# A change to a kernel

A Trainium2 kernel in raw Bass. Each change is traced through the code before it is run; then its result is given, and at the end why.

## The inputs

From the reference program:

~~~python
D_MODEL = 1024
BATCH = 1
SEQ = 256
DEPTH = 2
D_FF = 2816
GDN_HEADS = 8
GDN_DK = 128
GDN_DV = 128
CONV_K = 4
CHUNK = 64
MLA_HEADS = 8
Q_LORA = 384
KV_LORA = 256
QK_NOPE = 128
QK_ROPE = 64
V_HEAD = 128
ROPE_THETA = 10000.0
Q_BLOCK = 128
EPS = 1e-6
N_MOD = 9
GDN_QK = GDN_HEADS * GDN_DK
GDN_V = GDN_HEADS * GDN_DV
GDN_CONV_C = 2 * GDN_QK + GDN_V
MLA_QK = QK_NOPE + QK_ROPE
IN_SIZES = (GDN_CONV_C, GDN_V, GDN_HEADS, GDN_HEADS, Q_LORA, KV_LORA, QK_ROPE, D_MODEL, D_MODEL)
N_IN = GDN_CONV_C + GDN_V + 2 * GDN_HEADS + Q_LORA + KV_LORA + QK_ROPE + 2 * D_MODEL
GRID_W = 64
CTX_LEN = 256
N_MIXERS = 3
SSD_D_INNER = 2 * D_MODEL
SSD_HEAD_DIM = 64
SSD_N_HEADS = SSD_D_INNER // SSD_HEAD_DIM
SSD_N_GROUPS = 4
SSD_D_STATE = 128
SSD_CONV_W = 5
SSD_CHUNK = 128
SSD_GN = SSD_N_GROUPS * SSD_D_STATE
SSD_CONV_DIM = SSD_D_INNER + 2 * SSD_GN
SSD_IN_DIM = SSD_D_INNER + SSD_CONV_DIM + 2 * SSD_N_HEADS
POOL_WINDOWS = (2, 4, 8, 16)
POOL_GROUPS = 4
HY_ORDER = 2
def setup_inputs(seed=0):
    out = dict(first_inputs(seed))
    for name, value in second_inputs(seed + 1).items():
        if name != "x":
            out[name + "_2"] = value
    return out
def setup_inputs(seed=0):
    import zlib
    import numpy as np
    out = dict(_drawn_inputs(seed))
    spreads = {}
    factors = {'ada_b': 2.724,
     'mla_q_lat_gain': 8.0,
     'mla_kv_lat_gain': 4.514,
     'mla_q_norm': 8.0,
     'mla_k_norm': 8.0,
     'ctx_2': 3.927,
     'c_ctx_2': 3.368,
     'ssd_conv_b_2': 8.0,
     'ssd_d_2': 6.351,
     'ssd_norm_g_2': 13.66,
     'pool_b_2': 33.154,
     'pool_scale_2': 7.406}
    for name, (base, spread) in spreads.items():
        noise = np.random.default_rng([zlib.crc32(name.encode()), seed]).standard_normal(out[name].shape)
        drawn = base * np.exp(spread * noise) if base else spread * noise
        out[name] = __import__('jax').numpy.asarray(drawn.astype(out[name].dtype))
    for name, factor in factors.items():
        out[name] = (out[name] * factor).astype(out[name].dtype)
    return out
~~~

## The kernel

This version passes the check below. Parts that the changes do not touch are left out, as marked.

~~~python
import math
from contextlib import ExitStack
import numpy as np
import concourse.bass as bass
from concourse import mybir
from concourse.alu_op_type import AluOpType as ALU
ACT = mybir.ActivationFunctionType
F32, F32R, I32 = mybir.dt.float32, mybir.dt.float32r, mybir.dt.int32
AX = mybir.AxisListType
P = 128
T = 256
D = 1024
KD = D // P
FT = 2816 // P
EPS = 1e-6
N_MOD = 9
DEPTH = 2
UNIT = 8
SLOTS = 8
AHEAD = 4
# ... lines 21 to 24 left out
HEADS = 8
GROUP = 4
LEVELS = 5
HALF = P // 2
# ... lines 29 to 32 left out
SH = 32
ROWS = 2 * SH
N_X, N_BC = 16, 4
SW_RING = 6
Z_BANKS = (4, 7)
TINY = 1.0e-30
Q_TILES, K_TILES = 8, 8
LAT_Q, LAT_KV = 3, 2
ROPE = 64
# ... lines 42 to 73 left out
def constants():
# ... lines 75 to 81 left out
    row, col = i[:, None] % HALF, np.arange(HALF)[None, :]
# ... lines 83 to 103 left out
    for b in range(2):
        half = (i // ROPE == b).astype(np.float32)
# ... lines 106 to 115 left out
        rows, cols = box(T // GRID_W, w), box(GRID_W, w)
# ... lines 117 to 119 left out
def tiles(w):
    k, m = w.shape
    return w.reshape(k // P, P, m // P, P).transpose(0, 2, 1, 3)
def by_tile(w):
    return tiles(w).transpose(1, 2, 0, 3)
# ... lines 125 to 134 left out
    for at, v in parts:
        c[at : at + v.shape[0], 0] = v
    return c
def first_mix_units(w_in, q_up, kv_up, branch_a, branch_b, w_out):
    at = np.cumsum([0, 3072, 1024, 8, 8, 384, 256, 64, 1024, 1024])
# ... lines 140 to 152 left out
    out.append(by_row(kv[:, :, P:].reshape(256, -1)))
    gate_b, branch_a, branch_b = by_tile(gate_b), by_tile(branch_a), by_tile(branch_b)
    kinds = dict(a=branch_a, b=branch_b, g=gate_b)
    gates = np.stack([kinds[kind][m] for kind, m in GATE_UNITS])
    out += [by_tile(gate_a), gates, by_tile(w_out)]
    return out
GATE_UNITS = [("g", 0), ("g", 1)]
for _m in range(KD):
    GATE_UNITS += [("a", _m), ("b", _m)] + ([("g", _m + 2)] if _m + 2 < KD else [])
def ssd_in_units(w_in, context):
    xbc = w_in[:, 2048:5120][:, : (20 if context else 24) * P]
    dt = np.concatenate([w_in[:, 5120:5184], np.zeros((D, P - 64), np.float32)], 1)
# ... lines 165 to 172 stand in the diff
def ada_tiles(w):
    return w.T.reshape(-1, P, D)
class Stage:
    def __init__(self, kind, block, layer, n=0, on_ctx=False, n_conv=0, vec=0, n_vec=3, ada0=0, ada_n=0,
                 gate_add=0.0, gate_scale=None, what=None, ada_units=ADA_UNITS, late_gate=False):
# ... lines 178 to 196 left out
        at, n = PAR2[name]
        return p.par2[:, self.layer, at : at + n]
    def at(self, name):
        return self.base.get(name, 0)
# ... lines 201 to 205 left out
def signals(st):
# ... lines 207 to 231 left out
    if kind == "attn":
        n = dict(head_rinv=8, head_normed=8, masked=8, scored=8, weighed=8, weights_out=8, weights_turned=8, ob_out=8,
                 mixed=8, max_ready=8, exped=8, den_ready=8, gate_act=KD)
    if kind == "gates":
        n = dict(gate_act=KD, y_step=16, o_split=2, o_rounded=2, y_split=3, y_rounded=3, y_ready=8, x_ready=8)
    if kind == "ssd_in":
        k = st.n_conv
        n = dict(sturned=10 if st.on_ctx else 8, sturn_out=10 if st.on_ctx else 8, cols_done=1, cols_ready=1)
        n |= dict(xw_ready=16, state_sum=8, state_out=8) if st.on_ctx else dict(tables_rounded=1, cb_done=4, cb_out=4)
        n |= dict(proj_out=k + 1, conv_step=3 * k, conv_done=k, act_done=k, conv_pad=4,
                 gate_fn=5 if st.on_ctx else 6, dt_step=6 if st.on_ctx else 7, dt_ready=1 if st.on_ctx else 2)
    if kind == "mix":
# ... lines 244 to 250 stand in the diff
    if kind == "final":
        n = dict(sq_ready=SQ_STEPS if st.gathered else KD - 1, last_sq=1, sum_done=1, norm_step=1, root_ready=1, rinv_ready=1, y_normed=8)
    if st.ada_n:
        n |= dict(ada_summed=st.ada_n)
        if kind != "head":
            n |= dict(c_row_full=16, c_row_ready=1)
    if st.late_gate:
        n |= dict(mod_prep=2)
    return n
def plan_of(stages):
    base, unit, tile = {}, 0, 0
    for st in stages:
        st.base = dict(base)
        st.unit0 = unit
# ... lines 265 to 269 left out
class Program:
    def __init__(self, nc, ctx, stages, dram):
        self.nc, self.stages, self.dram = nc, stages, dram
# ... lines 273 to 301 left out
        self.mod_g = sb("mod_g", [P, 3, KD])
        self.row_parts = self.over("row_parts", 0, [P, T], F32R)
        self.cos = sb("cos", [P, T])
        self.sin = sb("sin", [P, T])
        self.neg_r = self.over("neg_r", 0, [P, 2, P], F32R)
        self.rows = sb("rows", [P, T])
        self.rows2 = self.rinv
        self.soft = sb("soft", [P, T])
# ... lines 310 to 343 left out
        self.rinv16 = self.soft
# ... lines 345 to 361 left out
        self.sz_sums = self.tmp[:, 4:8]
        self.sz_part = self.sin[:]
        self.sw = self.over("sw", 65536, [P, SW_RING, 3 * P])
        self.gy_hi = self.over("gy_hi", 16384, [P, 16, T], F32R)
# ... lines 366 to 371 stand in the diff
        self.p_hi = self.over("p_hi", 32768, [P, KD, T], F32R)
        self.p_lo = self.over("p_lo", 40960, [P, KD, T], F32R)
        self.head_row = self.over("head_row", 8192, [P, D])
        self.positions = self.tmp[:, 4].bitcast(I32)
# ... lines 376 to 383 left out
        self.psum = ctx.enter_context(nc.psum_tensor("psum", [P, 8, 512], F32))
        self.sem = {}
# ... lines 386 to 399 left out
    def c(self, name):
        at, n = CONST[name]
        return self.const[:, at : at + n]
    def pick(self, name, t):
        at = CONST[name][0]
        return self.const[:, at + 15 - t : at + 31 - t]
    def sxbc(self, t):
        return self.xl[:, t] if t < 16 else self.bc[:, t - 16]
# ... lines 408 to 425 left out
def split_hi(p, act, s, g=0):
    if isinstance(g, int):
        s, g = s + 8 * g, 0
        if s >= p.n_units:
            return
    slot, turn = s % SLOTS, s // SLOTS
    act.wait_ge(p.sem[f"raw_full_{slot}"], g * 16 + (turn + 1) * 16)
    p.nc.scalar.activation(
        p.w_hi[:, slot].rearrange("p k m -> p (k m)"), p.raw[:, slot], ACT.Copy
    ).then_inc(p.sem["hi_ready"], 1)
def split_lo(p, dve, s, g=0):
    if isinstance(g, int):
        s, g = s + 8 * g, 0
        if s >= p.n_units:
            return
    slot = s % SLOTS
    dve.wait_ge(p.sem["hi_ready"], g * 8 + (s + 1))
    p.nc.vector.tensor_tensor(
        p.w_lo[:, slot].rearrange("p k m -> p (k m)"), p.raw[:, slot],
        p.w_hi[:, slot].rearrange("p k m -> p (k m)").bitcast(F32), ALU.subtract,
    ).then_inc(p.sem["lo_ready"], 1)
def load_units(p, sp, late):
    w = p.dram["stream"]
    def load(g, c):
        if not isinstance(g, int) or g > 0:
            sp.wait_ge(p.sem["unit_done"], g * SLOTS + (c - SLOTS + 1))
        sp.dma_start(p.raw[:, c], w[g * SLOTS + c]).then_inc(p.sem[f"raw_full_{c}"], 16)
# ... lines 453 to 464 left out
def three_pass(p, out, slot, k, hi, lo, start, stop, skip=False):
    mm = p.nc.tensor.matmul
    mm(out, p.w_hi[:, slot, k], hi, start=start, stop=False, skip_group_check=skip)
    mm(out, p.w_lo[:, slot, k], hi, start=False, stop=False, skip_group_check=skip)
    return mm(out, p.w_hi[:, slot, k], lo, start=False, stop=stop, skip_group_check=skip)
def first_pair(p, pe, st, outs):
    a, u0, mm = st.at, st.unit0, p.nc.tensor.matmul
    one_bank = len(outs) == 1
    halves = [outs[0][:, 0:T], outs[0][:, T : 2 * T]] if one_bank else outs
    for b, out in enumerate(halves):
        pe.wait_ge(p.sem["lo_ready"], u0 + b + 1)
# ... lines 476 to 482 left out
    for b, out in enumerate(halves):
# ... lines 484 to 488 left out
        ins.then_inc(p.sem["unit_done"], 1)
# ... lines 490 to 527 left out
def prep_vector(p, dve, st):
# ... lines 529 to 540 left out
    if st.n_vec == 3:
        v.tensor_scalar(p.mod_g[:, n], mod[:, 2], st.gate_add, st.gate_scale[n], ALU.add, ALU.mult).then_inc(
            p.sem["mod_prep"], 1)
    dve.wait_ge(p.sem["mod_prep"], prep + st.n_vec)
def late_gate(p, dve, st):
    v, n, done = p.nc.vector, st.n, st.at("mod_prep")
    at = (3 * n + 2) * KD
# ... lines 548 to 551 left out
    dve.wait_ge(p.sem["mod_prep"], done + 1)
    v.tensor_scalar(p.mod_g[:, n], p.mod[:, 3 * n + 2], st.gate_add, st.gate_scale[n], ALU.add, ALU.mult).then_inc(
        p.sem["mod_prep"], 1)
    dve.wait_ge(p.sem["mod_prep"], done + 2)
def norm_gpsimd(p, pool, st):
    a, x, mult = st.at, st.x(p), ALU.mult
# ... lines 558 to 564 left out
    for m in range(KD - 1):
        if a("x_ready"):
            pool.wait_ge(p.sem["x_ready"], a("x_ready") - KD + m + 1)
# ... lines 568 to 574 left out
def last_square(p, dve, st):
# ... lines 576 to 582 left out
    if a("x_ready"):
        dve.wait_ge(p.sem["x_ready"], a("x_ready"))
    p.nc.vector.tensor_tensor(p.tmp[:, m], x[:, m], x[:, m], ALU.mult).then_inc(p.sem["last_sq"], 1)
def norm_tensor(p, pe, st):
    a, mm, ones = st.at, p.nc.tensor.matmul, p.c("ones")[:, 0:1]
# ... lines 588 to 602 left out
        ins = mm(p.psum[:, 3, c * P : c * P + P], p.root[:, c : c + 1].to_broadcast([P, P]), p.c("ident"),
                 start=True, stop=True)
    ins.then_inc(p.sem["rinv_ready"], 1)
def root_scalar(p, act, st):
    p.nc.scalar.activation(p.table[:], p.c("eps"), ACT.Sqrt)
    act.wait_ge(p.sem["sum_done"], st.at("sum_done") + 1)
    p.nc.scalar.activation(p.mean[:], p.psum[:, 2, 0:2], ACT.Sqrt, bias=p.c("eps"), scale=1.0 / D).then_inc(
        p.sem["root_ready"], 1)
def root_vector(p, dve, st):
    dve.wait_ge(p.sem["root_ready"], st.at("root_ready") + 1)
    p.nc.vector.reciprocal(p.root[:], p.mean[:]).then_inc(p.sem["norm_step"], 1)
# ... lines 614 to 659 left out
def ffn_tensor(p, pe, st):
    a, u0 = st.at, st.unit0
    def up(g, c):
        for b in range(2):
# ... lines 664 to 666 left out
            pe.wait_ge(p.sem["lo_ready"], g * 8 + (s + 1))
# ... lines 668 to 670 left out
            ins.then_inc(p.sem["unit_done"], 1)
# ... lines 672 to 679 left out
    for m in range(KD):
        if m >= 4:
            pe.wait_ge(p.sem["x_ready"], a("x_ready") + m - 3)
        for k in range(FT):
            unit, chunk = divmod(m * FT + k, UNIT)
            s = u0 + 2 * FT + unit
            if chunk == 0:
                pe.wait_ge(p.sem["lo_ready"], s + 1)
# ... lines 688 to 691 left out
            if chunk == UNIT - 1:
                ins.then_inc(p.sem["unit_done"], 1)
def ffn_scalar(p, act, st):
    a, u0, nc = st.at, st.unit0, p.nc
# ... lines 696 to 701 left out
    for t in range(FT):
# ... lines 703 to 705 left out
        act.wait_ge(p.sem["unit_done"], u0 + 2 * t + 2)
# ... lines 707 to 717 left out
def ffn_vector(p, dve, st):
    a, u0, nc, x = st.at, st.unit0, p.nc, st.x(p)
# ... lines 720 to 724 left out
    for t in range(FT):
# ... lines 726 to 728 left out
        dve.wait_ge(p.sem["unit_done"], u0 + 2 * t + 2)
# ... lines 730 to 744 left out
    for j in range(FT):
# ... lines 746 to 748 left out
        for m, end in enumerate(ends):
            if j == min(end + 1, FT - 1):
# ... lines 751 to 753 left out
                dve.wait_ge(p.sem["unit_done"], u0 + 2 * FT + end + 1)
                nc.vector.scalar_tensor_tensor(
                    x[:, m], p.psum[:, 4 + m % 4, 0:T], p.mod_g[:, st.n, m : m + 1], x[:, m], ALU.mult, ALU.add
                ).then_inc(p.sem["x_ready"], 1)
# ... lines 758 to 760 left out
def project_tensor(p, pe, st):
    a, u0, nc = st.at, st.unit0, p.nc
    def one(g, c):
        if not isinstance(g, int) or 8 * g + c >= 4:
            pe.wait_ge(p.sem["proj_out"], g * 8 + (a("proj_out") + c - 3))
        pe.wait_ge(p.sem["lo_ready"], g * 8 + (u0 + c + 1))
# ... lines 767 to 769 left out
        ins.then_inc(p.sem["unit_done"], 1)
# ... lines 771 to 778 left out
                ins = nc.tensor.matmul(p.psum[0:16, 7, 0:T], p.pick("row", h), p.inv[:, h], start=h == 0, stop=h == 15)
# ... lines 780 to 797 left out
def gate_cols(p, pe, st):
    a, mm, ident = st.at, p.nc.tensor.matmul, p.c("ident")
    rows = p.rows[0 : 32 + HEADS]
# ... lines 801 to 807 left out
def length_row(p, pe, st, t):
# ... lines 809 to 812 left out
    p.nc.tensor.matmul(
        p.psum[:, LENGTH_BANKS[t % 3], 0:T], p.pick_r[:, t : t + 1].to_broadcast([P, P]), p.len_parts[:],
        start=True, stop=True).then_inc(p.sem["len_row"], 1)
def project_scalar(p, act, st):
    a, u0, nc = st.at, st.unit0, p.nc
# ... lines 818 to 824 left out
    def head(g, c):
        if c > 1 or not isinstance(g, int) or g:
            split_hi(p, act, u0 + AHEAD + c, g)
        act.wait_ge(p.sem["unit_done"], g * 8 + (u0 + c + 1))
# ... lines 829 to 833 left out
        nc.scalar.activation(p.conv_in[:, c % 4, 3 : 3 + T], raw, ACT.Copy).then_inc(
# ... lines 835 to 851 left out
            nc.scalar.activation(p.rinv[0:16], p.rinv[0:16], ACT.Sqrt).then_inc(p.sem["o_root"], 1)
            act.wait_ge(p.sem["o_root"], a("o_root") + 1)
            nc.scalar.activation(p.len_parts[0:16], p.rinv[0:16], ACT.Copy).then_inc(p.sem["o_root"], 1)
# ... lines 855 to 859 left out
        act.wait_ge(p.sem["unit_done"], u0 + t + 1)
        out, func = (p.lat[:, (t - 25) % 7], ACT.Copy) if t < 31 else (p.z[:, t - 31], ACT.Silu)
        nc.scalar.activation(out, p.psum[:, PROJ_BANKS[t % 4], 0:T], func).then_inc(p.sem["proj_out"], 1)
def gate_scalar(p, act, st):
    f, a = p.nc.scalar.activation, st.at
    ba, dt_bias = p.lat[:, 6], st.par(p, "dt_bias")[32 : 32 + HEADS]
    soft, fn = p.soft[32 : 32 + HEADS], a("gate_fn")
# ... lines 867 to 871 left out
    f(soft, soft, ACT.Exp, scale=-1.0).then_inc(p.sem["gate_fn"], 1)
    act.wait_ge(p.sem["gate_fn"], fn + 4)
    f(soft, soft, ACT.Ln, bias=1.0).then_inc(p.sem["gate_fn"], 1)
# ... lines 875 to 881 left out
        pool.wait_ge(p.sem["unit_done"], st.unit0)
# ... lines 883 to 885 left out
        pool.wait_ge(p.sem["unit_done"], st.unit0 + 1)
# ... lines 887 to 889 left out
    a, u0, nc = st.at, st.unit0, p.nc
# ... lines 891 to 918 left out
            dve.wait_ge(p.sem["o_root"], a("o_root") + 2)
# ... lines 920 to 931 left out
            dve.wait_ge(p.sem["len_row"], a("len_row") + h + 1)
# ... lines 933 to 967 left out
        i, bank = h % GROUP, ROW_BANKS[h // GROUP][h % GROUP]
# ... lines 969 to 1009 left out
        at = lambda name, per: a(name) + gq * per
# ... lines 1011 to 1058 left out
    v, rows = p.nc.vector, p.rinv[0:16]
# ... lines 1060 to 1065 left out
    dve.wait_ge(p.sem["len_row"], gdn.at("len_row") + h + 1)
# ... lines 1067 to 1070 left out
    a, v, rows = st.at, p.nc.vector, p.var[0:16]
# ... lines 1072 to 1075 left out
def lat_split(p, dve, st, first, last):
    a, v, gain, b = st.at, p.nc.vector, st.par(p, "lat_gain"), first // LAT_Q
# ... lines 1078 to 1179 left out
def row_tiles(p, pe, gdn, gq):
    for i in range(GROUP):
        h = gq * GROUP + i
        for b in range(2):
            pick = p.pick_r[:, 32 - 32 * b + h : 33 - 32 * b + h].to_broadcast([P, P])
# ... lines 1185 to 1187 left out
def gdn_tensor(p, pe, st):
    a, nc, mm = st.at, p.nc, p.nc.tensor.matmul
    ident = p.c("ident")
# ... lines 1191 to 1209 left out
        at = lambda name, per: a(name) + gq * per
# ... lines 1211 to 1299 left out
        ins = mm(p.psum[0:16, 0, 0:T], p.pick("row", t // LAT_Q), p.lat_sq[:, t], start=t == 0, stop=t == LAT_Q + LAT_KV - 1)
# ... lines 1301 to 1311 left out
        ins = p.nc.tensor.matmul(p.psum[0:16, 5, 0:T], p.pick("row", h), p.o_square(h), start=h == 0, stop=h == HEADS - 1)
# ... lines 1313 to 1315 left out
        pe.wait_ge(p.sem["o_root"], gdn.at("o_root") + 1)
# ... lines 1317 to 1320 left out
    ).then_inc(p.sem["len_row"], 1)
# ... lines 1322 to 1359 left out
    a, u0, nc, mm = st.at, st.unit0, p.nc, p.nc.tensor.matmul
# ... lines 1361 to 1386 left out
    rows = p.psum[0:16, 6, 0:T]
    for u in range(6):
        pe.wait_ge(p.sem["lo_ready"], u0 + u + 1)
        for b in range(2):
            ins = tile(2 * u + b, LAT_Q, u * UNIT + 4 * b, 0)
        ins.then_inc(p.sem["unit_done"], 1)
# ... lines 1393 to 1401 left out
        pe.wait_ge(p.sem["lo_ready"], u0 + 6 + u + 1)
        for b in range(4):
            ins = tile(12 + 4 * u + b, LAT_KV, (6 + u) * UNIT + 2 * b, LAT_Q)
        ins.then_inc(p.sem["unit_done"], 1)
# ... lines 1406 to 1415 left out
        pe.wait_ge(p.sem["lo_ready"], u0 + 8 + k + 1)
# ... lines 1417 to 1429 left out
        ins.then_inc(p.sem["unit_done"], 1)
# ... lines 1431 to 1437 left out
        ins = mm(p.psum[:, 6, T + 16 * c : T + 16 * c + 16], p.rinv16[0:16, c * P : c * P + P], p.c("ident")[0:16, 0:16],
                 start=True, stop=True)
    ins.then_inc(p.sem["cols_done"], 1)
def up_scalar(p, act, st):
    a, u0, nc, f = st.at, st.unit0, p.nc, p.nc.scalar.activation
# ... lines 1443 to 1448 left out
                f(p.rinv[0:16], p.rinv[0:16], ACT.Sqrt).then_inc(p.sem["o_root"], 1)
# ... lines 1450 to 1452 left out
        act.wait_ge(p.sem["unit_done"], u0 + (j // 2 if j < 12 else 6 + (j - 12) // 4) + 1)
# ... lines 1454 to 1456 left out
    act.wait_ge(p.sem["unit_done"], u0 + 10)
# ... lines 1458 to 1464 left out
    a, u0, nc, v = st.at, st.unit0, p.nc, p.nc.vector
# ... lines 1466 to 1501 left out
def gate_a(p, pe, attn, m):
    s = attn.unit0 + m
    pe.wait_ge(p.sem["lo_ready"], s + 1)
# ... lines 1505 to 1507 left out
        ins = three_pass(p, p.psum[:, GATE_A_BANKS[m], 0:T], s % SLOTS, k, p.h_hi[:, k], p.h_lo[:, k], k == 0, k == UNIT - 1)
    ins.then_inc(p.sem["unit_done"], 1)
def gate_a_scalar(p, act, attn, m):
    act.wait_ge(p.sem["unit_done"], attn.unit0 + m + 1)
    p.nc.scalar.activation(p.tmp[:, m], p.psum[:, GATE_A_BANKS[m], 0:T], ACT.Tanh, scale=0.5).then_inc(p.sem["gate_act"], 1)
def attn_tensor(p, pe, st):
    a, nc, mm = st.at, p.nc, p.nc.tensor.matmul
    q0, q1, both = slice(0, P), slice(P, T), slice(0, T)
    def length(h):
        mm(p.psum[:, 2 + h % 2, 0:T], p.c("ident")[0:16, HEADS + h : HEADS + h + 1].to_broadcast([16, P]),
           p.rinv16[0:16], start=True, stop=True).then_inc(p.sem["head_rinv"], 1)
# ... lines 1519 to 1545 left out
                ins = nc.tensor.transpose(p.psum[:, 6, part], p.sm[:, h % (ATTN_AHEAD + 1), part], p.c("ident"))
# ... lines 1547 to 1556 left out
def attn_vector(p, dve, st):
# ... lines 1558 to 1569 left out
    for i in range(HEADS + 1):
# ... lines 1571 to 1586 left out
        if i:
            h = i - 1
            dve.wait_ge(p.sem["exped"], a("exped") + h + 1)
            v.reciprocal(p.rden[:, h % 2], p.den[:, h % 2]).then_inc(p.sem["den_ready"], 1)
# ... lines 1591 to 1595 left out
def attn_scalar(p, act, st):
# ... lines 1597 to 1600 left out
    for i in range(HEADS + ATTN_AHEAD + 1):
# ... lines 1602 to 1612 left out
        if ATTN_AHEAD <= i < HEADS + ATTN_AHEAD:
# ... lines 1614 to 1617 left out
            f(p.pt[:, h % 2], p.psum[:, 6, 0 : 3 * P], ACT.Copy).then_inc(p.sem["weights_out"], 1)
        if i > ATTN_AHEAD:
            h = i - ATTN_AHEAD - 1
            act.wait_ge(p.sem["mixed"], a("mixed") + h + 1)
            f(p.qn[:, h], p.psum[:, 4, 0:T], ACT.Copy).then_inc(p.sem["ob_out"], 1)
LAST_GATE = GATE_UNITS.index(("g", KD - 1))
Y_PARTS = ((0, 4), (4, 7), (7, 8))
def gates_tensor(p, pe, st):
    a, u0 = st.at, st.unit0
    pe.wait_ge(p.sem["ob_out"], a("ob_out"))
    freed = []
    for n, (kind, m) in enumerate(GATE_UNITS):
# ... lines 1630 to 1633 left out
        pe.wait_ge(p.sem["lo_ready"], u0 + n + 1)
# ... lines 1635 to 1640 left out
        ins.then_inc(p.sem["unit_done"], 1)
    for m in range(KD):
        s = u0 + len(GATE_UNITS) + m
        pe.wait_ge(p.sem["lo_ready"], s + 1)
        if m >= 4:
            pe.wait_ge(p.sem["x_ready"], a("x_ready") + m - 3)
# ... lines 1647 to 1651 left out
        ins.then_inc(p.sem["unit_done"], 1)
def gates_scalar(p, act, st):
    a, u0, f = st.at, st.unit0, p.nc.scalar.activation
# ... lines 1655 to 1657 left out
    for b, src in enumerate((p.qkv[:, 0:HEADS], p.qn[:])):
        f(p.o_hi[:, 8 * b : 8 * b + 8], src, ACT.Copy).then_inc(p.sem["o_rounded"], 1)
    def round_y(n):
        first, last = Y_PARTS[n]
        act.wait_ge(p.sem["y_ready"], a("y_ready") + last)
        f(p.h_hi[:, first:last], p.y[:, first:last], ACT.Copy).then_inc(p.sem["y_rounded"], 1)
    for n, (kind, m) in enumerate(GATE_UNITS):
        split_hi(p, act, u0 + AHEAD + n)
        if kind == "g":
            act.wait_ge(p.sem["unit_done"], u0 + n + 1)
# ... lines 1668 to 1677 left out
def gates_vector(p, dve, st):
    a, u0, v, x = st.at, st.unit0, p.nc.vector, st.x(p)
# ... lines 1680 to 1683 left out
    def low_y(n):
        first, last = Y_PARTS[n]
# ... lines 1686 to 1689 left out
    for n, (kind, m) in enumerate(GATE_UNITS):
        split_lo(p, dve, u0 + AHEAD + n)
        if kind == "a":
            dve.wait_ge(p.sem["unit_done"], u0 + n + 1)
# ... lines 1694 to 1696 left out
        if kind == "b":
            dve.wait_ge(p.sem["unit_done"], u0 + n + 1)
# ... lines 1699 to 1709 left out
    for m in range(KD):
# ... lines 1711 to 1713 left out
        dve.wait_ge(p.sem["unit_done"], u0 + len(GATE_UNITS) + 1 + m)
        v.scalar_tensor_tensor(
            x[:, m], p.psum[:, 4 + m % 4, 0:T], p.mod_g[:, 1, m : m + 1], x[:, m], ALU.mult, ALU.add
        ).then_inc(p.sem["x_ready"], 1)
SSD_BANKS = (5, 4, 7, 6)
def turned_at(st, u):
    if st.on_ctx and u in (8, 9):
# ... lines 1721 to 1729 left out
def ssd_in_tensor(p, pe, st):
    a, u0, mm, ident, n_bc = st.at, st.unit0, p.nc.tensor.matmul, p.c("ident"), st.n_dt
    last = 7 + 2 * st.on_ctx
    def turn(j):
        s0, s1 = turned_pair(st, j)
        pe.wait_ge(p.sem["act_done"], a("act_done") + (s1 - N_X + 1 if s1 >= N_X else s1 + n_bc + 1))
# ... lines 1736 to 1768 left out
    for u in range(2, st.n_conv + 1):
        if u >= 4:
            pe.wait_ge(p.sem["proj_out"], a("proj_out") + u - 3)
        pe.wait_ge(p.sem["lo_ready"], u0 + u + 1)
# ... lines 1773 to 1775 left out
        ins.then_inc(p.sem["unit_done"], 1)
# ... lines 1777 to 1780 left out
        if not st.on_ctx and u in (17, 19, 21, 23):
            b_by_c((u - 17) // 2)
        if st.on_ctx and u in (16, 20):
# ... lines 1784 to 1796 left out
def ssd_in_scalar(p, act, st):
    a, u0, f, n_bc = st.at, st.unit0, p.nc.scalar.activation, st.n_dt
# ... lines 1799 to 1814 left out
    def b_by_c(g):
        act.wait_ge(p.sem["cb_done"], a("cb_done") + g + 1)
        f(p.cbt[:, g], p.psum[:, 2 + g % 2], ACT.Copy).then_inc(p.sem["cb_out"], 1)
    def state(g):
        for d in range(2):
            act.wait_ge(p.sem["state_sum"], a("state_sum") + 2 * g + d + 1)
            f(p.state[:, d, g * 512 : g * 512 + 512], p.psum[:, 2 + d], ACT.Copy).then_inc(p.sem["state_out"], 1)
    if not st.on_ctx:
        f(p.ident_r[:], p.c("ident"), ACT.Copy).then_inc(p.sem["tables_rounded"], 1)
    for u in range(st.n_conv + 1):
# ... lines 1825 to 1827 left out
        act.wait_ge(p.sem["unit_done"], u0 + u + 1)
        raw = p.psum[:, SSD_BANKS[u % 4], 0:T]
        if u == n_bc:
            f(p.rows[0:ROWS], raw[0:ROWS], ACT.Copy).then_inc(p.sem["proj_out"], 1)
        else:
# ... lines 1833 to 1836 left out
            f(raw_in[:, k % 4, 2 : 2 + T], raw, ACT.Copy).then_inc(p.sem["proj_out"], 1)
# ... lines 1838 to 1843 left out
        if not st.on_ctx and u == n_bc + 3:
            act.wait_ge(p.sem["dt_step"], a("dt_step") + 7)
            f(p.row_parts[0:ROWS], p.rows[0:ROWS], ACT.Copy).then_inc(p.sem["gate_fn"], 1)
        if not st.on_ctx and u in (18, 20, 22, 24):
# ... lines 1848 to 1876 left out
def ssd_in_gpsimd(p, pool, st):
    a, raw_in = st.at, p.sconv_of(st)
    pool.wait_ge(p.sem["unit_done"], st.unit0)
# ... lines 1880 to 1899 left out
    a, u0, v, n_bc = st.at, st.unit0, p.nc.vector, st.n_dt
# ... lines 1901 to 1932 left out
def step_rows(p, dve, st):
# ... lines 1934 to 1939 left out
    rows, dt, decay, e = p.rows[0:ROWS], p.soft[0:ROWS], p.rinv[0:ROWS], p.var
# ... lines 1941 to 1954 left out
    else:
# ... lines 1956 to 1958 left out
        v.tensor_tensor(p.soft[0:ROWS], p.sin[0:ROWS], rows, ALU.subtract).then_inc(p.sem["dt_ready"], 1)
def turn_tiles(p, pe, st, sources, sem_done, sem_out):
    a = st.at
    for i, (s0, s1) in enumerate(sources):
        if i >= 4:
            pe.wait_ge(p.sem[sem_out], a(sem_out) + i - 3)
        for n in range(4):
            src = (s0, s1)[n // 2][:, n % 2 * P : n % 2 * P + P]
            ins = p.nc.tensor.transpose(p.psum[:, i % 4, n * P : n * P + P], src, p.c("ident"))
# ... lines 1968 to 1972 left out
def z_unit(p, pe, st, t):
    u0 = st.unit0
    if t >= 2:
        pe.wait_ge(p.sem["sz_made"], st.at("sz_made") + t - 1)
    pe.wait_ge(p.sem["lo_ready"], u0 + t + 1)
    for k in range(UNIT):
# ... lines 1979 to 1984 stand in the diff
    pe.wait_ge(p.sem["dt_ready"], a("dt_ready"))
    pe.wait_ge(p.sem["cols_ready"], a("cols_ready"))
    pe.wait_ge(p.sem["cb_out"], a("cb_out"))
    pe.wait_ge(p.sem["tables_rounded"], a("tables_rounded") + 1)
    def row(i):
        h, d = item(i)
        r = d * SH + h
        if i >= 4:
            pe.wait_ge(p.sem["sx_exp"], a("sx_exp") + i - 3)
        mm(p.psum[:, (i + 2) % 4], p.pick_r[:, r : r + 1].to_broadcast([P, P]),
           p.row_parts[:].unsqueeze(1).broadcast_to([P, 2, T]), start=True, stop=False)
        mask = p.neg_r[:, d]
        mm(p.psum[:, (i + 2) % 4, T * (1 - d) : T * (1 - d) + T], p.ident_r[:],
           mask.unsqueeze(1).broadcast_to([P, 2, P]), start=False, stop=True).then_inc(p.sem["g_row"], 1)
    def products(q):
        h, d = item(2 * q)
        bank = 5 + q // 2 % 2
        if d == 0 and q >= 4:
            pe.wait_ge(p.sem["sy_out"], a("sy_out") + q // 2 - 1)
# ... lines 2004 to 2015 left out
        ins.then_inc(p.sem["sy_part"], 1)
    for q in range(SH + 2):
        if q < SH:
            row(2 * q)
# ... lines 2020 to 2025 stand in the diff
            products(q - 2)
def mix_scalar(p, act, st):
    a, u0, f = st.at, st.unit0, p.nc.scalar.activation
    def tanh(t):
        act.wait_ge(p.sem["unit_done"], u0 + t + 1)
        if t >= 3:
            act.wait_ge(p.sem["sz_gated"], a("sz_gated") + t - 2)
        f(p.z_gate[t % 3][:], p.psum[:, Z_BANKS[t % 2], 0:T], ACT.Tanh, scale=0.5).then_inc(p.sem["gate_act"], 1)
    act.wait_ge(p.sem["cols_ready"], a("cols_ready"))
    act.wait_ge(p.sem["dt_ready"], a("dt_ready"))
    f(p.neg_r[:], p.c("neg").rearrange("p (d n) -> p d n", d=3)[:, 0:3:2], ACT.Copy).then_inc(
# ... lines 2037 to 2039 left out
    for q in range(SH):
        if q % 2 == 0 and q >= 4:
            tanh(q // 2)
        for i in (2 * q, 2 * q + 1):
# ... lines 2044 to 2049 left out
                act.wait_ge(p.sem["sy_part"], a("sy_part") + (i - SW_RING) // 2 + 1)
            at = (P, 3 * P, 4 * P) if d == 0 else (0, P, 3 * P)
            for s in range(2):
                ins = f(p.sw[:, i % SW_RING, at[s] - at[0] : at[s + 1] - at[0]], p.psum[:, (i + 2) % 4, at[s] : at[s + 1]], ACT.Exp,
                        bias=p.scols[:, 0, s, d * SH + h : d * SH + h + 1])
# ... lines 2055 to 2060 stand in the diff
        g, n = t // 4, t % 4
        pool.wait_ge(p.sem["sz_gated"], a("sz_gated") + t + 1)
        if n == 0:
            tt(p.sz_sums[:, g], p.sxbc(t), p.sxbc(t), ALU.mult).then_inc(p.sem["sz_sq"], 1)
            return
        if t > 1:
            pool.wait_ge(p.sem["sz_added"], a("sz_added") + 3 * g + n - 1)
        tt(p.sz_part, p.sxbc(t), p.sxbc(t), ALU.mult).then_inc(p.sem["sz_sq"], 1)
        pool.wait_ge(p.sem["sz_sq"], a("sz_sq") + t + 1)
        tt(p.sz_sums[:, g], p.sz_sums[:, g], p.sz_part, ALU.add).then_inc(p.sem["sz_added"], 1)
    for q in range(SH):
        for i in (2 * q, 2 * q + 1):
# ... lines 2073 to 2075 left out
            tt(p.c_exp[:, i % 4], p.sxbc(N_X + N_BC + i // 16), p.g_exp[:, i % 4], ALU.mult).then_inc(p.sem["c_dec"], 1)
# ... lines 2077 to 2080 left out
def mix_vector(p, dve, st):
    a, u0, v = st.at, st.unit0, p.nc.vector
    dve.wait_ge(p.sem["cb_out"], a("cb_out"))
    def gate(t):
        z = p.z_gate[t % 3][:]
        dve.wait_ge(p.sem["gate_act"], a("gate_act") + t + 1)
        v.scalar_tensor_tensor(z, z, 1.0, p.psum[:, Z_BANKS[t % 2], 0:T], ALU.add, ALU.mult).then_inc(p.sem["sz_made"], 1)
    def out(j):
# ... lines 2089 to 2091 left out
        ).then_inc(p.sem["sy_out"], 1)
        dve.wait_ge(p.sem["sy_out"], a("sy_out") + j + 1)
        dve.wait_ge(p.sem["sz_made"], a("sz_made") + j + 1)
        v.tensor_tensor(p.sxbc(j), p.sxbc(j), p.z_gate[j % 3][:], ALU.mult).then_inc(p.sem["sz_gated"], 1)
    gate(0)
    gate(1)
    for q in range(SH):
        for i in (2 * q, 2 * q + 1):
            h, d = item(i)
            dve.wait_ge(p.sem["sx_exp"], a("sx_exp") + i + 1)
            part = p.sw[:, i % SW_RING]
            v.tensor_tensor(part, part, p.cbt[:, h // 8, P * d : P * d + 3 * P], ALU.mult).then_inc(p.sem["sw_ready"], 1)
        if q % 2:
            split_lo(p, dve, u0 + AHEAD + q // 2)
# ... lines 2106 to 2177 stand in the diff
    def turn(i):
        pe.wait_ge(p.sem["h_ready"], a("h_ready") - KD + (2 * i + 2 if i < 3 else KD))
        for n in range(4):
            src = p.h_f32[:, 2 * i + n // 2, n % 2 * P : n % 2 * P + P]
            ins = p.nc.tensor.transpose(p.psum[:, i, n * P : n * P + P], src, p.c("ident"))
        ins.then_inc(p.sem["sturned"], 1)
    def pooled(g):
        pe.wait_ge(p.sem["sturn_out"], a("sturn_out") + g + 1)
        for t in (2 * g, 2 * g + 1):
            if t >= 4:
                pe.wait_ge(p.sem["mix_split"], a("mix_split") + t - 3)
# ... lines 2189 to 2192 left out
    def mixed(g):
        s = u0 + g // 2
        pe.wait_ge(p.sem["mix_split"], a("mix_split") + 2 * g + 2)
        if g % 2 == 0:
            pe.wait_ge(p.sem["lo_ready"], s + 1)
        if g == 1:
            pe.wait_ge(p.sem["sturn_out"], a("sturn_out") + 4)
        for b in range(2):
            t = 2 * g + b
            if t >= 4:
                pe.wait_ge(p.sem["x_ready"], a("x_ready") + t - 3)
# ... lines 2204 to 2206 left out
            if t % 4 == 3:
                ins.then_inc(p.sem["unit_done"], 1)
# ... lines 2209 to 2223 left out
def pool_scalar(p, act, st):
# ... lines 2225 to 2234 left out
    def high(g):
        for t in (2 * g, 2 * g + 1):
            act.wait_ge(p.sem["pooled"], a("pooled") + t + 1)
            f(p.p_hi[:, t], p.psum[:, 4 + t % 4, 0:T], ACT.Copy).then_inc(p.sem["mix_rounded"], 1)
# ... lines 2239 to 2253 left out
def pool_vector(p, dve, st):
    a, u0, v, x = st.at, st.unit0, p.nc.vector, st.x(p)
    bias = st.par(p, "pool_b")
    def low(g):
        for t in (2 * g, 2 * g + 1):
            dve.wait_ge(p.sem["mix_rounded"], a("mix_rounded") + t + 1)
            v.tensor_tensor(p.p_lo[:, t], p.psum[:, 4 + t % 4, 0:T], p.p_hi[:, t].bitcast(F32), ALU.subtract).then_inc(
                p.sem["mix_split"], 1)
    def out(g):
        for t in (2 * g, 2 * g + 1):
            if t % 4 == 3:
                dve.wait_ge(p.sem["unit_done"], u0 + t // 4 + 1)
# ... lines 2266 to 2271 left out
            v.tensor_tensor(x[:, t], x[:, t], p.sz[:, t % 2], ALU.add).then_inc(p.sem["x_ready"], 1)
    v.tensor_tensor(p.mod_g[:, 1], p.mod_g[:, 1], st.par(p, "pool_scale"), ALU.mult).then_inc(p.sem["pool_factor"], 1)
# ... lines 2274 to 2292 left out
def fetch_scalar(p, act, st):
    if st.at("x_ready"):
        act.wait_ge(p.sem["x_ready"], st.at("x_ready"))
# ... lines 2296 to 2299 left out
STAGES = {
    "tensor": dict(norm=norm_tensor, ffn=ffn_tensor, project=project_tensor, gdn=gdn_tensor,
                   up=up_tensor, attn=attn_tensor, gates=gates_tensor, ssd_in=ssd_in_tensor,
                   mix=mix_tensor, ssd_out=ssd_out_tensor, pool=pool_tensor, final=norm_tensor),
# ... lines 2304 to 2306 left out
    "vector": dict(norm=norm_vector, ffn=ffn_vector, project=project_vector, gdn=gdn_vector,
                   up=up_vector, attn=attn_vector, gates=gates_vector, ssd_in=ssd_in_vector,
                   mix=mix_vector, ssd_out=ssd_out_vector, pool=pool_vector, final=final_vector),
# ... lines 2310 to 2314 left out
def plan():
    stages = []
# ... lines 2317 to 2319 left out
    def branch(n, vec, tiles, which, n_vec=3, fetch=None, **more):
# ... lines 2321 to 2356 left out
    for at, st in enumerate(stages):
# ... lines 2358 to 2360 left out
        if st.kind in ("ffn", "gates", "ssd_out", "pool"):
            st.norm = next(nxt for nxt in stages[at + 1 :] if nxt.kind != "prep")
            st.norm.gathered = True
        if st.kind == "gdn":
            stages[at - 1].gdn = stages[at + 1].gdn = st
        if st.kind == "up":
            st.attn = stages[at + 1]
        if st.kind == "ssd_in":
            st.n_dt = N_BC if st.on_ctx else 2 * N_BC
            if st.on_ctx:
                st.next_norm = stages[at + 2]
# ... lines 2372 to 2377 stand in the diff
        p = Program(nc, ctx, stages, dram)
        loads = [(p.par1[:], dram["par1"]), (p.x[:], dram["x"])]
        late = [(p.const[:, N_FIRST:], dram["const"][:, N_FIRST:]), (p.par2[:], dram["par2"])]
        n_loads = p.n_loads = 16 * len(loads)
        block = ctx.enter_context(nc.Block())
        first = next(st for st in stages if st.kind == "norm")
        def walk(eng, which):
            for st in stages:
# ... lines 2386 to 2423 left out
def gather_inputs(i):
# ... lines 2425 to 2434 left out
    w_in = g("ssd_w_in")[0]
# ... lines 2436 to 2458 left out
    return dict(stream=stream, ada=ada, par1=par1, par2=par2, c=c, x=tokens(f("x")[0]), ctx=tokens(g("ctx")[0]), means=window_means(), const=constants(),
                positions=np.broadcast_to(f("positions").astype(np.int32), (P, T)))
# ... lines 2461 to 2474 left out
~~~

## The check

Each version is built for the chip and then run in the instruction-level simulator with its race detector on. The run must end, and the outputs must be finite and agree with the reference within bounds. A version can fail by a data race, a semaphore race, a deadlock, NaN or inf, wrong values, a read of memory that it has not written, or a refusal by the build. The simulator fills memory that was never written with NaN and refuses most reads of bytes that still belong to an earlier tile. The race detector takes semaphore waits and drains, with what follows from them, as order. Queue order serves between TensorE's matmuls and transposes, except in the row-tile case below; on another engine it does not order a compute instruction's write after an earlier compute instruction's read, whatever the distance. It also counts as data races, when nothing orders them, two engines on one PSUM bank and 32-partition quadrant, reads included; two matmuls from different row tiles of one tiling mode into one bank and quadrant; and two Pool instructions in which different Q7 cores both read or both write the same 16 partitions, the cores being counted from each operand's start partition. A wait on an engine's compute instruction covers its earlier compute instructions. Most reads of SBUF or PSUM bytes last written under another tensor's name are refused, padding included.

## Change 1, to the kernel above

~~~diff
--- before.py
+++ after.py
@@ -165,8 +165,8 @@
     xs, bc = xbc[:, : N_X * P], xbc[:, N_X * P :]
     return [by_tile(np.concatenate([bc, dt, xs], 1))]
 def ssd_out_units(w_in, w_out):
-    out = tiles(w_out).transpose(1, 0, 2, 3).reshape(KD * 2, UNIT, P, P).transpose(0, 2, 1, 3)
-    return [by_tile(w_in[:, :2048]), out]
+    out = tiles(w_out).reshape(4, 4, 4, 2, P, P).transpose(0, 2, 3, 1, 4, 5).reshape(KD * 2, UNIT, P, P)
+    return [by_tile(w_in[:, :2048]), out.transpose(0, 2, 1, 3)]
 def pool_units(w):
     w = w.reshape(4, 2, P, 2, P).transpose(0, 3, 1, 2, 4)
     return [w.reshape(2, UNIT, P, P).transpose(0, 2, 1, 3)]
@@ -244,7 +244,7 @@
         n = dict(tables_rounded=1, g_row=64, sx_exp=64, g_exp=64,
                  c_dec=64, sw_ready=64, sy_part=32, sy_out=16, gate_act=16, sz_made=16, sz_gated=16, sz_sq=16, sz_added=12)
     if kind == "ssd_out":
-        n = dict(sz_summed=1, sz_var=2, o_root=1, len_row=4, gy_scaled=16, mix_rounded=16, mix_split=16, x_ready=8)
+        n = dict(sz_summed=3, sz_var=4, o_root=2, len_row=4, gy_scaled=16, mix_rounded=16, mix_split=16, x_ready=8)
     if kind == "pool":
         n = dict(sturned=4, sturn_out=4, pooled=8, mix_rounded=8, mix_split=8, pool_out=6,
                  pool_factor=1, pool_step=8, x_ready=8)
@@ -366,6 +366,7 @@
         self.gy_lo = self.over("gy_lo", 32768, [P, 16, T], F32R)
         self.sz = self.over("sz", 65536, [P, 2, T])
         self.z_gate = (self.var, self.rinv, self.soft)
+        self.rinv_first, self.rinv_last = self.cos, self.soft
         self.means = self.over("means", 49152, [P, 2, 4, T])
         self.h_f32 = self.over("h_f32", 8192, [P, KD, T])
         self.h_tok = self.over("h_tok", 0, [P, 2, D])
@@ -1979,6 +1980,12 @@
         ins = three_pass(p, p.psum[:, Z_BANKS[t % 2], 0:T], (u0 + t) % SLOTS, k, p.h_hi[:, k], p.h_lo[:, k],
                          k == 0, k == UNIT - 1)
     ins.then_inc(p.sem["unit_done"], 1)
+def first_sums(p, pe, added, made):
+    pe.wait_ge(p.sem["sz_added"], added + 9)
+    pe.wait_ge(p.sem["sz_made"], made + N_X - 1)
+    for g in range(3):
+        ins = p.nc.tensor.matmul(p.psum[0:16, Z_BANKS[0], 0:T], p.pick("row", g), p.sz_sums[:, g], start=g == 0, stop=g == 2)
+    ins.then_inc(p.sem["sz_summed"], 1)
 def mix_tensor(p, pe, st):
     a, mm = st.at, p.nc.tensor.matmul
     pe.wait_ge(p.sem["proj_out"], a("proj_out"))
@@ -2020,6 +2027,8 @@
             row(2 * q + 1)
             if q == 0:
                 pe.wait_ge(p.sem["sturn_out"], a("sturn_out"))
+            if q == SH - 2:
+                first_sums(p, pe, a("sz_added"), a("sz_made"))
             if q % 2 and q >= 3 and q // 2 + 1 < N_X:
                 z_unit(p, pe, st, q // 2 + 1)
         if q >= 2:
@@ -2055,6 +2064,11 @@
             ins.then_inc(p.sem["sx_exp"], 1)
         if q % 2:
             split_hi(p, act, u0 + AHEAD + q // 2)
+    root_of(p, act, st.out, 0)
+def root_of(p, act, out, last):
+    rows = (p.rinv_first, p.rinv_last)[last][0:16]
+    act.wait_ge(p.sem["sz_var"], out.at("sz_var") + 2 * last + 2)
+    p.nc.scalar.activation(rows, rows, ACT.Sqrt).then_inc(p.sem["o_root"], 1)
 def mix_gpsimd(p, pool, st):
     a, tt = st.at, p.nc.gpsimd.tensor_tensor
     def square(t):
@@ -2106,72 +2120,100 @@
         elif q >= 4:
             out(q // 2 - 2)
             gate(q // 2)
+    inverse_of(p, dve, st.out, 0)
     out(N_X - 2)
     out(N_X - 1)
+def inverse_of(p, dve, out, last):
+    v, rows, done = p.nc.vector, (p.rinv_first, p.rinv_last)[last][0:16], out.at("sz_var") + 2 * last
+    dve.wait_ge(p.sem["sz_summed"], out.at("sz_summed") + last + 1)
+    v.tensor_scalar(rows, p.psum[0:16, (Z_BANKS[0], 3)[last], 0:T], 1.0 / 512, 4 * EPS, ALU.mult, ALU.add).then_inc(
+        p.sem["sz_var"], 1)
+    dve.wait_ge(p.sem["sz_var"], done + 1)
+    v.reciprocal(rows, rows).then_inc(p.sem["sz_var"], 1)
 def ssd_out_tensor(p, pe, st):
     a, u0, mm = st.at, st.unit0, p.nc.tensor.matmul
-    pe.wait_ge(p.sem["sy_out"], a("sy_out"))
-    for g in range(4):
-        pe.wait_ge(p.sem["sz_added"], a("sz_added") - 9 + 3 * g)
-        ins = mm(p.psum[0:16, 6, 0:T], p.pick("row", g), p.sz_sums[:, g], start=g == 0, stop=g == 3)
-    ins.then_inc(p.sem["sz_summed"], 1)
-    pe.wait_ge(p.sem["o_root"], a("o_root") + 1)
-    for g in range(4):
-        mm(p.psum[:, g, 0:T], p.c("ident")[0:16, g : g + 1].to_broadcast([16, P]), p.rinv16[0:16],
+    def row(g):
+        if g != 1 and g != 2:
+            pe.wait_ge(p.sem["o_root"], a("o_root") + (1 if g == 0 else 2))
+        rows = p.rinv_last if g == 3 else p.rinv_first
+        mm(p.psum[:, g, 0:T], p.c("ident")[0:16, g : g + 1].to_broadcast([16, P]), rows[0:16],
            start=True, stop=True).then_inc(p.sem["len_row"], 1)
-    for m in range(KD):
-        if m >= 2:
-            pe.wait_ge(p.sem["x_ready"], a("x_ready") + m - 1)
+    def unit(u):
+        g, half = divmod(u, 4)
+        s = u0 + u
+        if g == 0 and 1 <= half <= 2:
+            pe.wait_ge(p.sem["sy_out"], a("sy_out") - 2 + half)
+        pe.wait_ge(p.sem["lo_ready"], s + 1)
         for b in range(2):
-            s = u0 + 2 * m + b
-            pe.wait_ge(p.sem["lo_ready"], s + 1)
-            for k in range(UNIT):
-                if m == 0:
-                    pe.wait_ge(p.sem["mix_split"], a("mix_split") + 8 * b + k + 1)
-                ins = three_pass(p, p.psum[:, 4 + m % 2, 0:T], s % SLOTS, k, p.gy_hi[:, 8 * b + k], p.gy_lo[:, 8 * b + k],
-                                 k == 0 and b == 0, k == UNIT - 1 and b == 1)
-            ins.then_inc(p.sem["unit_done"], 1)
+            for k in range(4):
+                if half == 0 and b == 0:
+                    pe.wait_ge(p.sem["mix_split"], a("mix_split") + 4 * g + k + 1)
+                ins = three_pass(p, out_tile(p, 2 * half + b), s % SLOTS, 4 * b + k,
+                                 p.gy_hi[:, 4 * g + k], p.gy_lo[:, 4 * g + k],
+                                 g == 0 and k == 0 and (b == 0 or half == 3), g == 3 and k == 3, skip=True)
+            if u == N_X - 1 and b == 0:
+                ins.then_inc(p.sem["sz_summed"], 1)
+        ins.then_inc(p.sem["unit_done"], 1)
+    for g in range(3):
+        row(g)
+    for u in range(N_X):
+        unit(u)
+        if u == 0:
+            pe.wait_ge(p.sem["sz_added"], a("sz_added"))
+            mm(p.psum[0:16, 3, 0:T], p.pick("row", 3), p.sz_sums[:, 3], start=True, stop=True).then_inc(
+                p.sem["sz_summed"], 1)
+        if u == 5:
+            row(3)
 def ssd_out_scalar(p, act, st):
     a, u0, f = st.at, st.unit0, p.nc.scalar.activation
-    act.wait_ge(p.sem["sz_var"], a("sz_var") + 2)
-    f(p.rinv16[0:16], p.rinv16[0:16], ACT.Sqrt).then_inc(p.sem["o_root"], 1)
-    for t in range(N_X):
-        act.wait_ge(p.sem["gy_scaled"], a("gy_scaled") + t + 1)
-        f(p.gy_hi[:, t], p.sxbc(t), ACT.Copy).then_inc(p.sem["mix_rounded"], 1)
-        if t < 2:
-            split_hi(p, act, u0 + AHEAD + t)
-    for t in range(2, N_X):
+    for g in range(4):
+        for t in range(4 * g, 4 * g + 4):
+            act.wait_ge(p.sem["gy_scaled"], a("gy_scaled") + t + 1)
+            f(p.gy_hi[:, t], p.sxbc(t), ACT.Copy).then_inc(p.sem["mix_rounded"], 1)
+        if g == 0:
+            root_of(p, act, st, 1)
+        else:
+            split_hi(p, act, u0 + AHEAD + 2 * g - 2)
+            split_hi(p, act, u0 + AHEAD + 2 * g - 1)
+    for t in range(6, N_X):
         split_hi(p, act, u0 + AHEAD + t)
 def ssd_out_vector(p, dve, st):
     a, u0, v, x = st.at, st.unit0, p.nc.vector, st.x(p)
-    dve.wait_ge(p.sem["sz_summed"], a("sz_summed") + 1)
-    v.tensor_scalar(p.rinv16[0:16], p.psum[0:16, 6, 0:T], 1.0 / 512, 4 * EPS, ALU.mult, ALU.add).then_inc(p.sem["sz_var"], 1)
-    dve.wait_ge(p.sem["sz_var"], a("sz_var") + 1)
-    v.reciprocal(p.rinv16[0:16], p.rinv16[0:16]).then_inc(p.sem["sz_var"], 1)
     gain = st.par(p, "norm_g")
     def low(t):
         dve.wait_ge(p.sem["mix_rounded"], a("mix_rounded") + t + 1)
         v.tensor_tensor(p.gy_lo[:, t], p.sxbc(t), p.gy_hi[:, t].bitcast(F32), ALU.subtract).then_inc(p.sem["mix_split"], 1)
-    for t in range(N_X):
-        dve.wait_ge(p.sem["len_row"], a("len_row") + t // 4 + 1)
-        v.scalar_tensor_tensor(
-            p.sxbc(t), p.sxbc(t), gain[:, t : t + 1], p.psum[:, t // 4, 0:T], ALU.mult, ALU.mult
-        ).then_inc(p.sem["gy_scaled"], 1)
-        if t:
-            low(t - 1)
-        if t % 8 == 7:
-            split_lo(p, dve, u0 + AHEAD + t // 8)
-    low(N_X - 1)
-    for t in range(2, N_X):
+    for g in range(4):
+        dve.wait_ge(p.sem["len_row"], a("len_row") + g + 1)
+        for t in range(4 * g, 4 * g + 4):
+            v.scalar_tensor_tensor(
+                p.sxbc(t), p.sxbc(t), gain[:, t : t + 1], p.psum[:, g, 0:T], ALU.mult, ALU.mult
+            ).then_inc(p.sem["gy_scaled"], 1)
+            if t % 4:
+                low(t - 1)
+        low(4 * g + 3)
+        if g == 0:
+            inverse_of(p, dve, st, 1)
+        else:
+            split_lo(p, dve, u0 + AHEAD + 2 * g - 2)
+            split_lo(p, dve, u0 + AHEAD + 2 * g - 1)
+    for t in range(6, N_X):
         split_lo(p, dve, u0 + AHEAD + t)
-        if t % 2:
-            out_x(p, dve, st, x, t // 2 - 1)
+        if t >= 13:
+            out_x(p, dve, st, x, 2 * (t - 13))
+            out_x(p, dve, st, x, 2 * (t - 13) + 1)
     lead(p, dve, st)
+    out_x(p, dve, st, x, KD - 2)
     out_x(p, dve, st, x, KD - 1)
+def out_tile(p, m):
+    return p.psum[:, 0, 0:T] if m == KD - 1 else p.psum[:, 4 + m // 2, m % 2 * T : m % 2 * T + T]
 def out_x(p, dve, st, x, m):
-    dve.wait_ge(p.sem["unit_done"], st.unit0 + 2 * m + 2)
+    if m == KD - 2:
+        dve.wait_ge(p.sem["sz_summed"], st.at("sz_summed") + 3)
+    else:
+        dve.wait_ge(p.sem["unit_done"], st.unit0 + 13 + m // 2)
     p.nc.vector.scalar_tensor_tensor(
-        x[:, m], p.psum[:, 4 + m % 2, 0:T], p.mod_g[:, 1, m : m + 1], x[:, m], ALU.mult, ALU.add
+        x[:, m], out_tile(p, m), p.mod_g[:, 1, m : m + 1], x[:, m], ALU.mult, ALU.add
     ).then_inc(p.sem["x_ready"], 1)
 def pool_tensor(p, pe, st):
     a, u0, mm = st.at, st.unit0, p.nc.tensor.matmul
@@ -2372,6 +2414,7 @@
                 st.next_norm.gathered = st.next_norm.squared = True
             else:
                 st.mix = stages[at + 1]
+                st.mix.out = stages[at + 2]
     return stages
 def build(nc, dram, out, stages):
     with ExitStack() as ctx:
~~~

### Trace

1. The hunks in order.
   - `ssd_out_units`: weight order becomes group, half, tile, k.
   - `signals`: `sz_summed` 3, `sz_var` 4, `o_root` 2.
   - Aliases: `rinv_first` is `cos`, `rinv_last` is `soft`.
   - `first_sums`: group sums 0 to 2 into bank 4 during mix, called at q = 30.
   - `root_of` and `inverse_of`: run once in mix and once in ssd_out.
   - `ssd_out_*`: accumulation by groups, outputs in banks 4 to 7 and 0.
   - `out_tile`, `out_x`: new places and waits.
   - `plan`: `st.mix.out = stages[at + 2]`.

2. Weights. `tiles` gives (16 k, 8 m, P, P). Reshape (4,4,4,2) names g, kk, half, b. The transpose gives g, half, b, kk, so unit 4g+half holds index 4b+kk. The tensor code reads chunk `4 * b + k` for output `2 * half + b` and input `4 * g + k`. Unit 13 is g=3, half=1: outputs 2 and 3, inputs 12 to 15. The layout agrees.

3. Counts. `sz_summed`: one in `first_sums`, one after unit 0, one in unit 15 at b=0, making 3. `sz_var`: two per `inverse_of`, making 4. `o_root`: two. Mix addresses them through `out.at`, the base of ssd_out, so the early increments are the first ones past that base. The declared totals close this.

4. Can `first_sums` hang PE? z_unit t=15 is issued at q=29, so none follows. At q=30 PE has issued rows up to 61 and products up to 27. It waits for `sz_made` + 15, which is gate(14) on DVE at q=28. That gate needs tanh(14), hence z_unit 14 (issued at q=27) and `sz_gated` 12, which out(11) makes at q=26. Out(11) needs products 22 and 23, already issued. The `sz_added` + 9 wait needs square(11) on Pool. The call sites of `square` are left out. With a four-slot `c_exp`, Pool can be held at item 60 until products(28), so square(11) must fall before that. Out(11) occurs at q=26, leaving q=26 to 29 for it. The printed lines show no cycle, and this remains an unseen point.

5. Bank 4 in `first_sums`: earlier users are z_unit 14, tanh(14) on ACT and gate(14) on DVE. The wait on `sz_made` 15 covers gate(14), which itself waited on `gate_act`. Gate(15) reads bank 7. The mix products use banks 5 and 6 and the rows 0 to 3. The bank is free.

6. Bank 4 afterwards: DVE reads it in `inverse_of`, ACT waits on `sz_var` + 2, and PE `row(0)` waits on `o_root` + 1 before unit 0 writes bank 4. Is ACT still reading banks 0 to 2 when the rows write them? `root_of` stands after ACT's whole mix loop, so the same wait covers its exponentials. Rows 1 and 2 follow on PE.

7. Output banks. m=0,1 use bank 4; 2,3 bank 5; 4,5 bank 6; 6 bank 7; 7 bank 0. Unit 1 waits `sy_out` at total minus 1, so out(14), which read bank 5, is done. Unit 2 waits for the total, so out(15) has left bank 6. Gate(15), the last reader of bank 7, precedes out(15) on DVE and is covered by unit 2's wait. Bank 0 is first overwritten in unit 3; unit 0 waited `mix_split` 4, and low(3) follows all four reads of row 0.

8. Written bits. For half 0, start is true only at g=0, k=0, b=0. The Trainium skill's PSUM page says `first_mm` clears the whole 2 KiB bank on the written quadrants, so the b=1 columns find clear bits and overwrite, then accumulate. A start on b=1 would harm b=0, and the condition avoids it. For half 3 the two outputs lie in banks 7 and 0, and each gets its start. Later groups have no start in these banks. The group-3 sum and row 3 use bank 3, apart from them.

9. Bank 3: the sum follows the ACT readers by step 6. DVE reads it in the second `inverse_of`; row(3), after unit 5, waits `o_root` + 2 and so follows that read. DVE group 3 waits `len_row` 4. Closed both ways.

10. Does DVE scale `sxbc(t)` while Pool still squares it? The old wait for all `sz_added` before any row is gone. Groups 0 to 2 touch t=0 to 11; `first_sums` waited for nine adds, which cover those squares. Group 3 touches 12 to 15 and follows `sz_added` total, sum, root and row 3. The order survives.

11. `soft` is also `z_gate[2]`, used for t=14. The write in the second `inverse_of` waits on the group-3 sum, hence on Pool's last adds, hence on `sz_gated` 16, which covers out(14)'s read. A same-engine write after read is thus ordered by semaphores. `cos` is written in rows 0:16 by DVE before reciprocal, root and PE read them. Other uses of `cos` are in left-out lines; its partner `sin` is already overwritten by `sz_part`. Apart from the reads through `rinv_first`, nothing printed reads it after mix.

12. ACT writes `gy_hi` after `gy_scaled`, which follows out(15) on DVE, hence all products. Pool may still square 13 to 15, touching `xl`, `sin` and `tmp[:, 4:8]`. The place of `tmp` is left out; nothing printed puts it under `gy_hi` or `gy_lo`.

13. Values: `sz_sums` 0 to 2 reach rows 0 to 2, group 3 reaches row 3; the unused rows become about 4e-6 before the reciprocal and stay finite. `ident[0:16, g]` selects the right row from the right buffer.

14. Splits. Mix leaves units 0 to 3 ready. ssd_out splits t=0,1 in g=1, 2,3 in g=2, 4,5 in g=3, then 6 to 15: sixteen in order on both engines. Unit 5 needs t=1, from group 1, before row(3). Unit 6 needs group 2, which needs only row 2. At t=15 the slot needs unit 11 done, and PE waits on nothing later from DVE. No cycle.

15. `out_x`: m=0,1 wait 13 units, 2,3 wait 14, 4,5 wait 15, m=7 waits 16. m=6 waits `sz_summed` + 3, raised on its last product, while PE continues in bank 0. The `x_ready` order stays 0 to 7. `lead` now runs with six tiles out instead of seven; its body is left out.

16. Weighing: PSUM reuse, bit clearing, counts and unit order all close. The riskiest new access is `first_sums` into bank 4, closed by `pe.wait_ge(p.sem["sz_made"], made + N_X - 1)`. What remains unseen is `square`'s schedule, `cos`, `tmp` and `lead`. The forecast is a pass.

Verdict before the run: it passes the check (chance of passing: 80 in 100).

### Result

The version passed the check. It also gave the right result on a Trainium2 chip.

## Why change 1 passed

A near version failed with a data race:

~~~text
PsumBankConflict: PSUM bank conflict (core 0): DVE READ(psum) and the earlier PE WRITE(psum) both use PSUM bank 7, partitions 0-31, and nothing orders them: the earlier instruction is PE instruction #17832 and engine DVE is only synchronized with PE instructions through #17820.
Prior Instruction I-29780 :  PE Matmult out=[dt.float32@psum_set+3840:[[4096, 128], [1, 256]]] in=[dt.float32r@gy_lo_set+3840:[[4096, 128], [1, 256]], dt.float32r@w_hi_set+3968:[[8192, 128], [1, 128]]] start_tensor_calc=False stop_tensor_calc=True tile_size=(128, 128) tile_position=(0, 0)  update:S[unit_done]++1
[cut]
~~~

From that version to this one:

~~~diff
--- before.py
+++ after.py
@@ -2149,7 +2149,7 @@
                 if half == 0 and b == 0:
                     pe.wait_ge(p.sem["mix_split"], a("mix_split") + 4 * g + k + 1)
-                ins = three_pass(p, p.psum[:, 4 + half, b * T : b * T + T], s % SLOTS, 4 * b + k,
+                ins = three_pass(p, out_tile(p, 2 * half + b), s % SLOTS, 4 * b + k,
                                  p.gy_hi[:, 4 * g + k], p.gy_lo[:, 4 * g + k],
-                                 g == 0 and b == 0 and k == 0, g == 3 and k == 3, skip=True)
+                                 g == 0 and k == 0 and (b == 0 or half == 3), g == 3 and k == 3, skip=True)
             if u == N_X - 1 and b == 0:
                 ins.then_inc(p.sem["sz_summed"], 1)
@@ -2206,4 +2206,6 @@
     out_x(p, dve, st, x, KD - 2)
     out_x(p, dve, st, x, KD - 1)
+def out_tile(p, m):
+    return p.psum[:, 0, 0:T] if m == KD - 1 else p.psum[:, 4 + m // 2, m % 2 * T : m % 2 * T + T]
 def out_x(p, dve, st, x, m):
     if m == KD - 2:
@@ -2212,5 +2214,5 @@
         dve.wait_ge(p.sem["unit_done"], st.unit0 + 13 + m // 2)
     p.nc.vector.scalar_tensor_tensor(
-        x[:, m], p.psum[:, 4 + m // 2, m % 2 * T : m % 2 * T + T], p.mod_g[:, 1, m : m + 1], x[:, m], ALU.mult, ALU.add
+        x[:, m], out_tile(p, m), p.mod_g[:, 1, m : m + 1], x[:, m], ALU.mult, ALU.add
     ).then_inc(p.sem["x_ready"], 1)
 def pool_tensor(p, pe, st):
~~~

The tightest place is the last unit, u = 15, which finishes output 6 (b = 0) and output 7 (b = 1). DVE reads output 6 after `dve.wait_ge(p.sem["sz_summed"], st.at("sz_summed") + 3)`, raised by the last b = 0 product, while PE still runs the b = 1 products.

In the near version both outputs sat in bank 7, at `4 + half`, in columns 0 to 255 and 256 to 511. The message shows this: a DVE read in bank 7 against PE #17832, a `gy_lo` product that increments `unit_done`, with DVE synchronized only through #17820. The difference is 12, which is four k steps of three matmuls, exactly the b = 1 half. The columns differ, but the rule goes by bank and quadrant; the message and the Trainium skill's PSUM page agree on it, and that page reports a hardware error for such a pair.

Here `out_tile` returns `p.psum[:, 0, 0:T] if m == KD - 1`, so PE's tail runs in bank 0 and the early read of bank 7 meets no writer. Bank 0 needs its own start, supplied by `(b == 0 or half == 3)`. Row 0's readers in bank 0 are finished, because unit 0 waits for `mix_split` through tile 3.

The trace in hindsight. The forecast was right. Steps 7, 8 and 15 decide it together: output 7 in bank 0, a start for each of banks 7 and 0, and output 6 released early while PE continues in bank 0. Step 15 never says that sharing bank 7 would be a conflict, and step 16 names `first_sums` as the riskiest access; the near version shows the output 6 read to be the tighter one. Step 4 rested on the left-out calls of `square` and the use of `c_exp`, step 11 on other uses of `cos`, step 12 on the place of `tmp`, step 15 on the body of `lead`. The simulator pass settles these doubts for this program, and the chip run gave the right result.

To carry over. When a semaphore releases one PSUM output before the end of a matmul unit, check which bank the unit's remaining matmuls write: separate columns of one bank do not protect the reader. If an output moves to a bank of its own, check that its first matmul there has its own start.
